# A change to a kernel

A Trainium2 kernel in raw Bass. Each change is traced through the code before it is run; then its result is given, and at the end why.

## The inputs

From the reference program:

~~~python
D_MODEL = 1024
BATCH = 1
SEQ = 512
DEPTH = 1
MEM_LEN = 256
HG_HEADS = 4
HG_KEY_DIM = 128
HG_VAL_DIM = 128
HG_KW = HG_HEADS * HG_KEY_DIM
HG_VW = HG_HEADS * HG_VAL_DIM
HG_CHUNK = 64
ATT_Q_HEADS = 8
ATT_KV_HEADS = 2
ATT_GROUP = ATT_Q_HEADS // ATT_KV_HEADS
ATT_HEAD_DIM = 64
ATT_QW = ATT_Q_HEADS * ATT_HEAD_DIM
ATT_KVW = ATT_KV_HEADS * ATT_HEAD_DIM
WINDOW = 128
ATT_BLOCK = 128
ROPE_THETA = 500000.0
ROT_DIM = ATT_HEAD_DIM // 4
MEM_HEADS = 4
MEM_HEAD_DIM = D_MODEL // MEM_HEADS
D_FF = 2816
CONV_WIDTH = 3
NORM_EPS = 1e-6
IN_SPLITS = (HG_KW, HG_KW, HG_KW, HG_VW, HG_VW, ATT_QW, ATT_KVW, ATT_KVW, D_MODEL, D_MODEL)
IN_COLS = sum(IN_SPLITS)
SPLIT_IDX = [int(c) for c in np.cumsum(IN_SPLITS)[:-1]]
CHUNK = 64
Q_BLOCK = 128
EPS = 1e-6
MLA_HEADS = 8
MLA_NOPE = 64
MLA_ROPE = 32
MLA_V = 64
MLA_Q_RANK = 384
MLA_KV_RANK = 256
ROPE_BASE = 10000.0
MLA_WIDTH = MLA_HEADS * MLA_V
DSA_HEADS = 8
DSA_HEAD_DIM = 64
DSA_WIDTH = DSA_HEADS * DSA_HEAD_DIM
def setup_inputs(seed=0):
    out = dict(first_inputs(seed))
    for name, value in second_inputs(seed + 1).items():
        if name != "x":
            out[name + "_2"] = value
    return out
def setup_inputs(seed=0):
    import zlib
    import numpy as np
    out = dict(_drawn_inputs(seed))
    spreads = {}
    factors = {'norm_mix': 4.625,
     'lower_bounds': 3.299,
     'hg_norm': 6.87,
     'attn_sink': 8.0,
     'norm_mem': 8.0,
     'norm_mem_kv': 8.0,
     'norm_ffn': 3.68,
     'conv_b': 8.0,
     'final_norm': 2.766,
     'norm_g_2': 4.432,
     'g_q_lat_2': 8.0,
     'g_kv_lat_2': 8.0}
    for name, (base, spread) in spreads.items():
        noise = np.random.default_rng([zlib.crc32(name.encode()), seed]).standard_normal(out[name].shape)
        drawn = base * np.exp(spread * noise) if base else spread * noise
        out[name] = __import__('jax').numpy.asarray(drawn.astype(out[name].dtype))
    for name, factor in factors.items():
        out[name] = (out[name] * factor).astype(out[name].dtype)
    return out
~~~

## The kernel

This version passes the check below. Parts that the changes do not touch are left out, as marked.

~~~python
from contextlib import ExitStack
import numpy as np
import concourse.bass as bass
from concourse import mybir
F32, F32R, I32 = mybir.dt.float32, mybir.dt.float32r, mybir.dt.int32
ACT = mybir.ActivationFunctionType
ALU = mybir.AluOpType
AX = mybir.AxisListType
P = 128
S = 512
ST = S // P
D = 1024
# ... lines 13 to 18 left out
HG_HEADS = 4
HG_SCALE = 128 ** -0.5
LEVELS = 7
HALF = P // 2
LQ = LEVELS * HALF
UNITS = ST + 1
# ... lines 25 to 85 left out
TURNED, _ = running([(f"head{h}", 1) for h in range(HG_HEADS)] + [("v_a", 1)] + [(f"mem{h}", 2) for h in range(MEM_HEADS)]
# ... lines 87 to 93 left out
KINDS = {
    "window": dict(heads=[0, 4, 1, 5, 2, 6, 3, 7], keys=band, per_round=8, banks=1, out="att"),
    "memory": dict(heads=list(range(MEM_HEADS)), keys=lambda i: (0, 2), per_round=4, banks=2, out="mem_out"),
    "mla": dict(heads=list(range(8)), keys=causal, per_round=8, banks=1, out="y_a"),
    "dsa": dict(heads=list(range(8)), keys=causal, per_round=8, banks=1, out="y_b"),
# ... lines 99 to 113 left out
CONST_R = [("Qf", LQ), ("Qb", LQ), ("Kf", LQ), ("Kb", LQ), ("Pf", P), ("Uf", P), ("Pb", P), ("Ub", P), ("all", P)]
# ... lines 115 to 119 left out
def build(nc, stream, xT, memT, pos, vecs, ident_d, const_r, const_a, const_d, sink_d, relb_d, gvec, outT):
    with ExitStack() as ctx:
# ... lines 122 to 155 left out
        qT = place("qT", [P, HG_HEADS, S])
        kk = place("kk", [P, 2, HG_HEADS, S])
# ... lines 158 to 287 left out
        f_made, lf_made, lf_turned, lh_made, lft_made, zero_one = (
            sem(n) for n in ("f_made", "lf_made", "lf_turned", "lh_made", "lft_made", "zero_one"))
        dec_done, exp_done, x_made, k_made = (sem(n) for n in ("dec_done", "exp_done", "x_made", "k_made"))
        kiz_made, kpz_made = sem("kiz_made"), sem("kpz_made")
        sc_done, masked, s_made = sem("sc_done"), sem("masked"), sem("s_made")
        cross_done, cross_out, o_done, o_out = (sem(n) for n in ("cross_done", "cross_out", "o_done", "o_out"))
# ... lines 294 to 333 left out
        def _(pe):
# ... lines 335 to 346 left out
                r = n_slot[0] % SPL
                n_slot[0] += 1
                pe.wait_ge(split_done, n_slot[0])
                return r
            def open_bank(g):
                if g >= 2:
                    out_of_bank(pe, g - 2)
                return bank(g % 2)
            def three(out, a, b, first, last):
                mm(out, a[0], b[0], start=first, stop=False)
                mm(out, a[0], b[1], start=False, stop=False)
                return mm(out, a[1], b[0], start=False, stop=last)
            def weight(r, j):
                return wH[:, r, P * j:P * j + P], wL[:, r, P * j:P * j + P]
            def parts(h, l, n):
                return [(h[:, k, :], l[:, k, :]) for k in range(n)]
            def project(stage, c0, n, xs, width=S, inputs=None):
                for c in range(c0, c0 + n):
                    out = open_bank(FIRST[stage] + c)[:, :width]
                    for k, x in enumerate(xs):
                        if k % BLK == 0:
                            r = open_slot()
                        if inputs is not None and c == c0:
                            pe.wait_ge(nl_made, SPLIT[inputs] + k + 1)
                        last = three(out, weight(r, k % BLK), x, k == 0, k == len(xs) - 1)
                        if k % BLK == BLK - 1 or k == len(xs) - 1:
                            last.then_inc(multiplied, 1)
            def turn_chunk(stage, raw, at, k, tiles=ST):
                out_of_bank(pe, FIRST[stage] + raw)
                out = open_bank(FIRST[stage] + at)
                for t in range(tiles):
                    cs = slice(P * t, P * t + P)
                    last = nc.tensor.transpose(out[:, cs], vraw[:, k % 2, cs], ident[:, :])
                last.then_inc(v_turned, 1)
            def values(stage, j):
                if j in RAW_AT:
                    project(stage, j, 1, n_parts)
                else:
                    c = TURN_AT.index(j)
                    turn_chunk(stage, RAW_AT[c], j, TURNED[stage] + c)
            def halves(stage, first, n_slots, k_n, xs, then=None):
                for s in range(n_slots):
                    g = FIRST[stage] + first(s)
                    r = open_slot()
                    for half in range(2):
                        out = open_bank(g + half)
                        for k in range(k_n):
                            last = three(out, weight(r, k_n * half + k), xs[k], k == 0, k == k_n - 1)
                    last.then_inc(multiplied, 1)
                    if then is not None:
                        then(s)
            def rotate(name, n, src, raw, perm):
                m = ROTATE[name] + n
                out_of_bank(pe, raw)
                if m >= 2:
                    pe.wait_ge(rot_used, m - 1)
                mm(bank(2 + m % 2), perm, src, start=True, stop=True).then_inc(rot_done, 1)
            def head_step(h, j):
                if j < 4:
                    project(f"head{h}", j, 1, n_parts, inputs="mix" if h + j == 0 else None)
                else:
                    turn_chunk(f"head{h}", 3, 4, TURNED[f"head{h}"])
            def recurrence(beside):
                def sums_of(out, d, i, m, first=True, last=True):
                    mm(out, lftH[:, d, i, :], m, start=first, stop=False)
                    return mm(out, lftL[:, d, i, :], m, start=False, stop=last)
                def turn_logs(h):
                    pe.wait_ge(lf_made, h + 1)
                    if h:
                        pe.wait_ge(exp_done, UNITS * h)
                    for d in range(2):
                        for i in range(ST):
                            cs = slice(P * i, P * i + P)
                            last = nc.tensor.transpose(bank(2 + d)[:, cs], lf[:, d, cs], ident[:, :])
# ... lines 421 to 428 stand in the diff
                        sums_of(bank(2)[:, cs], d, i, c_r("Pb" if d else "Pf"))
                        sums_of(bank(3)[:, cs], 1 - d, i, c_r("Uf" if d else "Ub"))
                        d = 0 if i >= 2 else 1
                        far = {3: 2, 0: 1}.get(i)
                        for b, dd, name in ((4, d, "Pb" if d else "Pf"), (5, 1 - d, "Uf" if d else "Ub")):
                            last = sums_of(bank(b)[:, cs], dd, i, c_r(name), last=far is None)
                            if far is not None:
                                last = sums_of(bank(b)[:, cs], dd, far, c_r("all"), first=False)
                    last.then_inc(dec_done, 1)
                def tile_decays(h, i):
                    if i == 1:
                        pe.wait_ge(cross_out, h + 1)
                    else:
                        pe.wait_ge(exp_done, UNITS * h + 1 + i)
                    for b, (d, name) in enumerate([(0, "Qf"), (1, "Qb"), (0, "Kf"), (1, "Kb")]):
                        last = sums_of(bank(2 + b)[:, :LQ], d, i, c_r(name, 0, LQ))
                    last.then_inc(dec_done, 1)
                def tile_scores(h, i):
                    n = ST * h + i
                    pe.wait_ge(x_made, UNITS * h + 2 + i)
                    if n:
                        pe.wait_ge(masked, n)
                    for l in range(LEVELS):
                        cs = slice(P * l, P * l + P)
                        mm(pair[3][:, cs], X[:, n % 2, 1, cs], X[:, n % 2, 0, cs], start=True, stop=True)
                    cs = slice(P * i, P * i + P)
                    if i == 0:
                        pe.wait_ge(k_made, h + 1)
                    mm(pair[3][:, P * LEVELS:], kfb[:, cs], qT[:, h, cs], start=True, stop=True).then_inc(sc_done, 1)
# ... lines 458 to 464 stand in the diff
                        mm(out[:, ts], E[:, b, 1, cs], E[:, b, 0, ts], start=True, stop=True)
                        far = slice(2 * P, 4 * P) if j < 2 else slice(0, 2 * P)
                        last = mm(out[:, far], E[:, b, 3, cs], E[:, b, 2, far], start=True, stop=True)
                    last.then_inc(cross_done, 1)
# ... lines 469 to 498 stand in the diff
                    if h:
                        pe.wait_ge(o_std, h)
                    mm(bank(7), ones[:, :], sq[:, h % 2, :], start=True, stop=True).then_inc(o_sum, 1)
            def attention(name, terms, value, probs, turned, beside=lambda x: None):
                kind = KINDS[name]
                units, u0, n = kind["units"], kind["first"], len(kind["units"])
                per, banks, k0 = kind["per_round"], kind["banks"], SPLIT[kind["out"]]
                def scores(x):
                    (h, i), u = units[x], u0 + x
                    a, b = kind["keys"](i)
                    if x >= 2:
                        pe.wait_ge(a_max, u - 1)
                    pairs = terms(h, i, slice(P * a, P * b))
                    for t, (w, m) in enumerate(pairs):
                        last = mm(bank(2 + u % 2)[:, :P * (b - a)], w, m, start=t == 0, stop=t == len(pairs) - 1)
                    last.then_inc(a_sc, 1)
                def turn_probs(x):
                    (h, i), u = units[x], u0 + x
                    a, b = kind["keys"](i)
                    pe.wait_ge(a_prob, u + 1)
                    if x >= 2:
                        pe.wait_ge(a_pt, u - 1)
                    for t in range(b - a):
                        cs = slice(P * t, P * t + P)
                        last = nc.tensor.transpose(bank(4 + u % 2)[:, cs], probs[:, u % 4, cs], ident[:, :])
                    last.then_inc(a_turn, 1)
                def weigh(j):
                    h = kind["heads"][j]
                    rnd = ST * j // per
                    pe.wait_ge(a_pt, u0 + ST * (j + 1))
                    ahead = 2 if banks == 1 else 1
                    if ST * j % per == 0 and rnd >= ahead:
                        pe.wait_ge(nt_made, k0 + banks * (rnd - ahead + 1))
                    for bk in range(banks):
                        out = bank(6 + (rnd % 2 if banks == 1 else bk))
                        for n_t, (t, qs) in enumerate(kind["serves"]):
                            w, rows = value(h, t, bk)
                            last = mm(out[rows, qs], w, turned[:, j % 2, t, qs], start=n_t == 0,
                                      stop=n_t == len(kind["serves"]) - 1)
                    last.then_inc(a_pv, 1)
                for x in range(n + PV_LAG):
                    if x < n:
                        scores(x)
                        beside(x)
                    if 0 <= x - TURN_LAG < n:
                        turn_probs(x - TURN_LAG)
                    y = x - PV_LAG
                    if y >= 0 and units[y][1] == ST - 1:
                        weigh(y // ST)
            def mix_step(stage, k, branch):
                if k % 4 < 2:
                    project(stage, k, 1, n_parts)
                    return
                half = k % 4 - 2
                out = open_bank(FIRST[stage] + k)
                if half == 0:
                    open_slot()
                r = (n_slot[0] - 1) % SPL
                for i in range(4):
                    last = three(out, weight(r, 4 * half + i), branch[i], i == 0, i == 3)
                if half == 1:
                    last.then_inc(multiplied, 1)
            def head_rows(h):
                return slice(64 * (h % 2), 64 * (h % 2) + 64)
            n_parts = parts(nH, nL, DC)
            pe.wait_ge(ones_set, 2)
            norm_sum("mix")
            pe.wait_ge(ld_a, 48)
            for j in range(5):
                head_step(0, j)
            pe.wait_ge(zero_one, 1)
            def head_beside(h, j):
                if h + 1 < HG_HEADS:
                    head_step(h + 1, j)
# ... lines 573 to 584 left out
            def window_terms(h, i, keys):
                rows = slice(64 * (h // 4), 64 * (h // 4) + 64)
                return [(qa[rows, h % 4, P * i:P * i + P], ka[rows, keys])]
# ... lines 588 to 621 left out
            def mem_terms(h, i, keys):
# ... lines 623 to 671 left out
            def mla_terms(h, i, keys):
                qs = slice(P * i, P * i + P)
                return [(qn[head_rows(h), h // 2, qs], kn[head_rows(h), h // 2, keys]),
                        (qp[:, h // 4, qs], kpz[:, h % 4, keys])]
# ... lines 676 to 683 left out
            def dsa_terms(h, i, keys):
                return [(qb[head_rows(h), h // 2, P * i:P * i + P], kb[head_rows(h), h // 2, keys])]
# ... lines 686 to 693 left out
        def _(act):
# ... lines 695 to 713 left out
                    A(sq[:, a % 2, :width] if c else sums[:, :width], x[:, c, :], ACT.Square).then_inc(sq_made, 1)
            def deviation(name, width=S):
                i = NORMS.index(name)
                act.wait_ge(sum_done, i + 1)
                if i:
                    act.wait_ge(r_made, i)
                A(std[:, :width], bank(7)[:, :width], ACT.Sqrt, scale=1.0 / (P * CHUNKS[name]), bias=EPS).then_inc(std_made, 1)
            def norm(name, x, ready):
                squares(name, x, ready)
                deviation(name)
            def raw_out(stage, at, k, width=S):
                copy_out(stage, at, vraw[:, k % 2, :width], lambda b: b[:, :width])
            def turned_out(stage, at, k, dst, width=S, scale=1.0, few=P):
                act.wait_ge(v_turned, k + 1)
                copy_out(stage, at, dst, lambda b: b[:, :width].rearrange("p (t k) -> p t k", k=P)[:, :, :few], scale)
            def values_out(stage, dst):
                for j in range(8):
                    if j in RAW_AT:
                        raw_out(stage, j, TURNED[stage] + RAW_AT.index(j))
                    else:
                        c = TURN_AT.index(j)
                        turned_out(stage, j, TURNED[stage] + c, dst[:, :, P * c:P * c + P])
            def high(name, c, dst, width=S):
                k = SPLIT[name] + c
                act.wait_ge(nt_made, k + 1)
                A(dst, nt[:, k % 2, :width], ACT.Copy).then_inc(nh_made, 1)
            def highs(name, dst, chunks, width=S):
                for c in range(chunks):
                    high(name, c, dst[:, c, :], width)
            def sigmoids(stage, n):
                for c in range(n):
                    b, _ = product(stage, c)
                    y = SILU[stage] + c
                    if c >= 2:
                        out_of_bank(act, FIRST[stage] + c - 2)
                    A(sgb[:, y % 2, :], b, ACT.Sigmoid).then_inc(sg_made, 1)
            def head_out(h, j):
                stage = f"head{h}"
                if j < 2:
                    b, free = product(stage, j)
                    A(kk[:, j, h, :], b, ACT.Sigmoid).then_inc(free, 1)
                elif j == 2:
                    b, _ = product(stage, j)
                    if h:
                        out_of_bank(act, FIRST[f"head{h - 1}"] + 2)
                    A(sgb[:, h % 2, :], b, ACT.Sigmoid).then_inc(sg_made, 1)
                elif j == 3:
                    raw_out(stage, 3, TURNED[stage])
                else:
                    turned_out(stage, 4, TURNED[stage], vr[:, :, P * h:P * h + P])
            def recurrence(beside):
                two = [x[:, :].rearrange("p (b t) -> p b t", b=2) for x in pair]
                def logs(h):
                    act.wait_ge(f_made, h + 1)
                    A(lf[:, :, :], lf[:, :, :], ACT.Ln).then_inc(lf_made, 1)
                def logs_high(h):
                    act.wait_ge(lf_turned, h + 1)
                    A(lftH[:, :, :, :].rearrange("p d t k -> p (d t k)"), pair[1][:, :], ACT.Copy).then_inc(lh_made, 1)
                def decays(n, width):
                    act.wait_ge(dec_done, n + 1)
                    if n >= 2:
                        act.wait_ge(x_made, n - 1)
                        if (n - 2) % UNITS == 0:
                            act.wait_ge(cross_done, (n - 2) // UNITS + 1)
                    for b in range(2):
                        last = A(E[:, n % 2, 2 * b:2 * b + 2, :width], two[1 + b][:, :, :width], ACT.Exp)
                    last.then_inc(exp_done, 1)
                def cross_copies(h):
                    act.wait_ge(cross_done, h + 1)
                    if h:
                        act.wait_ge(o_done, h)
                    for j in range(ST):
                        for a, b in ((0, P * j), (P * j + P, S)):
                            if b > a:
                                last = A(Sg[:, j, a:b], bank(2 + j)[:, a:b], ACT.Copy)
# ... lines 789 to 810 stand in the diff
                    act.wait_ge(o_out, h + 1)
                    if h >= 2:
                        act.wait_ge(o_sum, h - 1)
                    A(sq[:, h % 2, :], qT[:, h, :], ACT.Square).then_inc(o_sq, 1)
                    act.wait_ge(o_sum, h + 1)
                    A(E[:, 0, h, :], bank(7), ACT.Sqrt, scale=1.0 / P, bias=EPS).then_inc(o_std, 1)
            def attention(name, probs, turned, dst, sink=False, beside=lambda x: None):
                kind = KINDS[name]
                units, u0, n = kind["units"], kind["first"], len(kind["units"])
                per, banks = kind["per_round"], kind["banks"]
                for x in range(n + OUT_LAG + 2):
                    if x < n:
                        (h, i), u = units[x], u0 + x
                        a, b = kind["keys"](i)
                        st = stat[:, u % 4, :]
                        act.wait_ge(a_neg, u + 1)
                        if sink:
                            A(st[:, 3:4], sinks[:, h:h + 1], ACT.Exp, bias=st[:, 1:2])
                        px = probs[:, u % 4, :P * (b - a)]
                        A(px, px, ACT.Exp, bias=st[:, 1:2], accum_out=st[:, 2:3]).then_inc(a_exp, 1)
                        beside(x)
                    y = x - TURN_LAG
                    if 0 <= y < n:
                        (h, i), u = units[y], u0 + y
                        a, b = kind["keys"](i)
                        act.wait_ge(a_turn, u + 1)
                        j = y // ST
                        if i == 0 and j >= 2:
                            act.wait_ge(a_pv, kind["first_head"] + j - 1)
                        A(turned[:, j % 2, a:b, P * i:P * i + P],
                          bank(4 + u % 2)[:, :P * (b - a)].rearrange("p (t q) -> p t q", q=P), ACT.Copy).then_inc(a_pt, 1)
                    y = x - OUT_LAG - 1
                    if 0 <= y < n and y % per == per - 1:
                        for bk in range(banks):
                            c = (y // per) * banks + bk
                            high(kind["out"], c, dst[:, c, :])
            def mix_out(stage, k, sg, before=None):
                if k % 4 < 2:
                    c = 2 * (k // 4) + k % 4
                    y = 4 * (c // 2) + 2 + c % 2
                    if c >= 4:
                        out_of_bank(act, FIRST[stage] + y - 8)
                    elif before is not None:
                        out_of_bank(act, FIRST[before] + y + 8)
                    bk, free = product(stage, k)
                    A(sg[:, c % 4, :], bk, ACT.Sigmoid).then_inc(free, 1)
            def merge(stage, sg, dst, name, before):
                for k in range(16):
                    mix_out(stage, k, sg, before)
                    if k % 4 == 1 and k >= 4:
                        for c in (k // 2 - 2, k // 2 - 1):
                            high(name, c, dst[:, c, :])
                for c in (DC - 2, DC - 1):
                    high(name, c, dst[:, c, :])
            def residual(stage):
                return lambda c: out_of_bank(act, FIRST[stage] + c)
            act.dma_start(vec[:, :], vecs).then_inc(ld_vec, 16)
            act.dma_start(posi[:, :], pos.partition_broadcast(P)).then_inc(ld_pos, 16)
            act.dma_start(ident[:, :], ident_d).then_inc(ld_a, 16)
            act.dma_start(landing[:, :], const_r).then_inc(ld_r, 16)
            act.dma_start(sinks[:, :], sink_d.partition_broadcast(P)).then_inc(ld_a, 16)
            act.dma_start(cA[:, :], const_a).then_inc(ld_a, 16)
            act.wait_ge(lb_diff, 1)
            A(lbs[:, 16:32], lbs[:, 16:32], ACT.Exp).then_inc(lb_exp, 1)
            norm("mix", hT, lambda c: act.wait_ge(ld_x, 16 * DC // 2) if c == 0 else None)
            highs("mix", nH, DC)
            for j in range(5):
                head_out(0, j)
            act.wait_ge(angle_s, 1)
            A(sinA[:, :], sinA[:, :], ACT.Sin).then_inc(tables, 1)
            act.wait_ge(angle_c, 1)
            A(cosA[:, :], cosA[:, :], ACT.Sin, bias=float(np.pi / 2)).then_inc(tables, 1)
            def head_beside(h, j):
                if h + 1 < HG_HEADS:
                    head_out(h + 1, j)
# ... lines 886 to 896 left out
            attention("window", wx, wPT, attH, sink=True,
                      beside=lambda x: mix_out("rec_mix", x // 2, sgA) if x % 2 == 0 else None)
# ... lines 899 to 928 left out
            attention("memory", mx, mPT, moH, beside=mem_beside)
# ... lines 930 to 1008 left out
            attention("dsa", dx, dPT, ybH, beside=bias_beside)
# ... lines 1010 to 1019 left out
        def _(dve):
# ... lines 1021 to 1095 left out
                a = vec[:, VEC["lower"]:VEC["lower"] + 16].rearrange("p (d l h) -> p d l h", d=2, l=2)
                m = lbs[:, 0:8].rearrange("p (d h) -> p d h", d=2)
                e = lbs[:, 16:32].rearrange("p (d l h) -> p d l h", d=2, l=2)
                own(V.tensor_tensor(m, a[:, :, 0, :], a[:, :, 1, :], ALU.max))
                own(V.tensor_tensor(e[:, :, 0, :], a[:, :, 0, :], m, ALU.subtract))
                V.tensor_tensor(e[:, :, 1, :], a[:, :, 1, :], m, ALU.subtract).then_inc(lb_diff, 1)
                dve.wait_ge(lb_exp, 1)
                own(V.tensor_tensor(m, e[:, :, 0, :], e[:, :, 1, :], ALU.add))
                own(V.reciprocal(m, m))
                own(V.tensor_tensor(lbs[:, 32:40].rearrange("p (d h) -> p d h", d=2), e[:, :, 0, :], m, ALU.mult))
                own(V.tensor_scalar(lbs[:, 40:48], lbs[:, 32:40], -1.0, 1.0, ALU.mult, ALU.add))
                own(V.tensor_scalar(lbs[:, 48:56], lbs[:, 32:40], 1.0, None, ALU.subtract))
            def lb(which, d, h):
                i = 32 + 8 * which + 4 * d + h
                return lbs[:, i:i + 1]
            def recurrence():
                def forget(h):
                    for d in range(2):
                        out_of_bank(dve, FIRST[f"head{h}"] + d)
                        own(V.tensor_scalar(lf[:, d, :], kk[:, d, h, :], lb(1, d, h), lb(0, d, h), ALU.mult, ALU.add))
                    V.tensor_scalar(lf[:, :, :], lf[:, :, :], LN_FLOOR, None, ALU.max).then_inc(f_made, 1)
                def keys(h):
                    for d in range(2):
                        own(V.tensor_scalar(kk[:, d, h, :], kk[:, d, h, :], lb(2, d, h), lb(1, d, h), ALU.mult, ALU.add))
                    if h:
                        dve.wait_ge(sc_done, ST * h)
                    V.tensor_tensor(kfb[:, :], kk[:, 0, h, :], kk[:, 1, h, :], ALU.add).then_inc(k_made, 1)
                def cross(h):
                    n = UNITS * h
                    dve.wait_ge(exp_done, n + 1)
                    e = E[:, n % 2, :, :]
                    V.tensor_tensor(e[:, 0, :], e[:, 0, :], qT[:, h, :], ALU.mult)
                    V.tensor_tensor(e[:, 2, :], e[:, 2, :], qT[:, h, :], ALU.mult)
                    for b, view in ((1, "p (a two k) -> p two a k"), (3, "p (two a k) -> p two a k")):
                        for d in range(2):
                            x = e[:, b, :].rearrange(view, two=2, k=P)[:, d]
                            last = V.tensor_tensor(x, x, kk[:, d, h, :].rearrange(view, two=2, k=P)[:, d], ALU.mult)
                    last.then_inc(x_made, 1)
                def tile(h, i):
                    n, m = UNITS * h + 1 + i, ST * h + i
                    dve.wait_ge(exp_done, n + 1)
                    if m >= 2:
                        dve.wait_ge(sc_done, m - 1)
                    cs = slice(P * i, P * i + P)
                    for l in range(LEVELS):
                        c = 1 << l
                        def two(x):
                            return x.rearrange("p (b two c) -> p two b c", two=2, c=c)
                        ls, xs = slice(HALF * l, HALF * l + HALF), slice(P * l, P * l + P)
                        for kind, half, b, src in ((0, 1, 0, qT[:, h, cs]), (0, 0, 1, qT[:, h, cs]),
                                                   (1, 0, 2, kk[:, 0, h, cs]), (1, 1, 3, kk[:, 1, h, cs])):
                            last = V.tensor_tensor(two(X[:, m % 2, kind, xs])[:, half],
                                                   E[:, n % 2, b, ls].rearrange("p (b c) -> p b c", c=c),
                                                   two(src)[:, half], ALU.mult)
                    last.then_inc(x_made, 1)
                def select(h, i):
                    m = ST * h + i
                    dve.wait_ge(sc_done, m + 1)
                    if m:
                        dve.wait_ge(s_made, m)
                    V.tensor_tensor(lev[:, :, :], pair[3][:, :].rearrange("p (l t) -> p l t", l=8),
                                    c_a("level", 0, 8 * P).rearrange("p (l t) -> p l t", l=8),
                                    ALU.mult).then_inc(masked, 1)
                    dve.wait_ge(masked, m + 1)
                    if h and i == 0:
                        dve.wait_ge(o_done, h)
                    V.tensor_reduce(Sg[:, i, P * i:P * i + P], lev[:, :, :].rearrange("p l t -> p t l"),
                                    AX.X, ALU.add).then_inc(s_made, 1)
                def logs_low(h):
                    dve.wait_ge(lh_made, h + 1)
                    V.tensor_tensor(lftL[:, :, :, :].rearrange("p d t k -> p (d t k)"), pair[1][:, :],
                                    lftH[:, :, :, :].rearrange("p d t k -> p (d t k)").bitcast(F32),
                                    ALU.subtract).then_inc(lft_made, 1)
                def queries(h):
                    dve.wait_ge(sg_made, SILU["q_r"] + h + 1)
# ... lines 1171 to 1199 stand in the diff
                    V.scalar_tensor_tensor(out=qT[:, h, :], in0=qT[:, h, :], scalar=vcol("hg_norm", h), in1=E[:, 0, h, :],
                                           op0=ALU.mult, op1=ALU.mult).then_inc(o_norm, 1)
            def rotary_angles():
                dve.wait_ge(ld_pos, 16)
                own(V.tensor_copy(ang[:, :], posi[:, :]))
                own(V.tensor_scalar(ang[:, :], ang[:, :], vcol("inv_freq", 0), None, ALU.mult))
                pi = float(np.float32(3.1415925))
                for out, shift, lo, hi, done in ((sinA, 0.0, -pi, pi, angle_s),
                                                 (cosA, 0.25, -1.5 * np.pi + 1e-6, 0.5 * np.pi - 1e-6, angle_c)):
                    own(V.tensor_scalar(turn[:, :], ang[:, :], 1.0 / TWO_PI, shift, ALU.mult, ALU.add))
                    own(V.tensor_scalar(turn[:, :], turn[:, :], ROUND, None, ALU.add))
                    own(V.tensor_scalar(turn[:, :], turn[:, :], ROUND, None, ALU.subtract))
                    src = ang
                    for part in (PI_A, PI_B, PI_C):
                        own(V.scalar_tensor_tensor(out=out[:, :], in0=turn[:, :], scalar=-part, in1=src[:, :],
                                                   op0=ALU.mult, op1=ALU.add))
                        src = out
                    V.tensor_scalar(out[:, :], out[:, :], lo, hi, ALU.max, ALU.min).then_inc(done, 1)
            def attention(name, x_buf, scale, mask, hi, lo, bias=None, sink=False, gate=None,
                          beside=lambda x: None):
                kind = KINDS[name]
                units, u0, n = kind["units"], kind["first"], len(kind["units"])
                per, banks = kind["per_round"], kind["banks"]
                def row_max(x):
                    (h, i), u = units[x], u0 + x
                    a, b = kind["keys"](i)
                    w, st = P * (b - a), stat[:, u % 4, :]
                    dve.wait_ge(a_sc, u + 1)
                    if x >= 4:
                        dve.wait_ge(a_turn, u - 3)
                    sx, src, by = x_buf[:, u % 4, :w], bank(2 + u % 2)[:, :w], scale
                    if bias is not None:
                        own(V.scalar_tensor_tensor(out=sx, in0=src, scalar=scale, in1=bias(h, i),
                                                   op0=ALU.mult, op1=ALU.add))
                        src, by = sx, 1.0
                    V.tensor_tensor_reduce(out=sx, in0=src, in1=mask(i), scale=by, scalar=LOWEST, op0=ALU.add,
                                           op1=ALU.max, accum_out=st[:, 0:1]).then_inc(a_max, 1)
                    dve.wait_ge(a_max, u + 1)
                    if sink:
                        V.tensor_scalar(st[:, 1:2], st[:, 0:1], sinks[:, h:h + 1], -1.0, ALU.max, ALU.mult).then_inc(a_neg, 1)
                    else:
                        V.tensor_scalar(st[:, 1:2], st[:, 0:1], -1.0, None, ALU.mult).then_inc(a_neg, 1)
                def normalise(x):
                    (h, i), u = units[x], u0 + x
                    a, b = kind["keys"](i)
                    px, st = x_buf[:, u % 4, :P * (b - a)], stat[:, u % 4, :]
                    dve.wait_ge(a_exp, u + 1)
                    total = st[:, 2:3]
                    if sink:
                        own(V.tensor_tensor(st[:, 4:5], st[:, 2:3], st[:, 3:4], ALU.add))
                        total = st[:, 4:5]
                    own(V.reciprocal(st[:, 5:6], total))
                    V.tensor_scalar(px, px, st[:, 5:6], None, ALU.mult).then_inc(a_prob, 1)
                for x in range(n + OUT_LAG + 3):
                    if x < n:
                        row_max(x)
                    if 0 <= x - NORM_LAG < n:
                        normalise(x - NORM_LAG)
                    if x < n:
                        beside(x)
                    y = x - OUT_LAG
                    if 0 <= y < n and y % per == per - 1:
                        rnd = y // per
                        for bk in range(banks):
                            c = rnd * banks + bk
                            out = open_split(kind["out"], c)
                            dve.wait_ge(a_pv, kind["first_head"] + y // ST + 1)
                            src = bank(6 + (rnd % 2 if banks == 1 else bk))
                            if gate is None:
                                V.tensor_copy(out, src).then_inc(nt_made, 1)
                            else:
                                V.tensor_tensor(out, src, gate[:, c, :], ALU.mult).then_inc(nt_made, 1)
                    y = x - OUT_LAG - 2
                    if 0 <= y < n and y % per == per - 1:
# ... lines 1274 to 1324 left out
            attention("window", wx, ATT_SCALE, band_mask, attH, attL, sink=True,
                      beside=lambda x: first_branch("rec_mix", x // 8, sgA, mtA) if x % 8 == 6 else None)
# ... lines 1327 to 1436 left out
def level_constants():
    out = {n: np.zeros((P, LQ), np.float32) for n in ("Qf", "Qb", "Kf", "Kb")}
# ... lines 1439 to 1499 left out
def weight_stream(a):
# ... lines 1501 to 1539 left out
    for h in range(HG_HEADS):
# ... lines 1541 to 1550 left out
def feature_vectors(a):
# ... lines 1552 to 1557 left out
    lower = a["lower_bounds"].reshape(2, 2, HG_HEADS, P).transpose(3, 0, 1, 2).reshape(P, 16)
# ... lines 1559 to 1586 left out
~~~

## The check

Each version is built for the chip and then run in the instruction-level simulator with its race detector on. The run must end, and the outputs must be finite and agree with the reference within bounds. A version can fail by a data race, a semaphore race, a deadlock, NaN or inf, wrong values, a read of memory that it has not written, or a refusal by the build. The simulator fills memory that was never written with NaN and refuses most reads of bytes that still belong to an earlier tile.

## Change 1, to the kernel above

~~~diff
--- before.py
+++ after.py
@@ -421,8 +421,6 @@
                     last.then_inc(lf_turned, 1)
                 def cross_decays(h):
                     pe.wait_ge(lft_made, h + 1)
-                    if h:
-                        pe.wait_ge(o_out, h)
                     for i in range(ST):
                         cs = slice(P * i, P * i + P)
                         d = 0 if i % 2 else 1
@@ -458,7 +456,10 @@
                 def cross_scores(h):
                     b = (UNITS * h) % 2
                     pe.wait_ge(x_made, UNITS * h + 1)
-                    pe.wait_ge(exp_done, UNITS * h + 2)
+                    if h:
+                        pe.wait_ge(o_out, h)
+                    else:
+                        pe.wait_ge(exp_done, 2)
                     for j in range(ST):
                         out, cs, t = bank(2 + j), slice(P * j, P * j + P), j ^ 1
                         ts = slice(P * t, P * t + P)
@@ -469,30 +470,34 @@
                 def output(h):
                     pe.wait_ge(cross_out, h + 1)
                     pe.wait_ge(s_made, ST * (h + 1))
-                    if h + 1 < HG_HEADS:
-                        pe.wait_ge(lft_made, h + 2)
+                    pe.wait_ge(exp_done, UNITS * (h + 1) + (2 if h + 1 < HG_HEADS else 0))
                     for j in range(ST):
                         last = mm(bank(2), vr[:, j, P * h:P * h + P], Sg[:, j, :], start=j == 0, stop=j == ST - 1)
                     last.then_inc(o_done, 1)
                 turn_logs(0)
+                cross_decays(0)
+                tile_decays(0, 0)
                 for h in range(HG_HEADS):
-                    cross_decays(h)
+                    more = h + 1 < HG_HEADS
                     beside(h, 0)
-                    tile_decays(h, 0)
-                    beside(h, 1)
-                    beside(h, 2)
                     cross_scores(h)
                     tile_scores(h, 0)
                     tile_decays(h, 1)
-                    beside(h, 3)
+                    beside(h, 1)
                     tile_decays(h, 2)
                     tile_scores(h, 1)
+                    beside(h, 2)
                     tile_decays(h, 3)
                     tile_scores(h, 2)
+                    if more:
+                        turn_logs(h + 1)
+                    beside(h, 3)
+                    tile_scores(h, 3)
+                    if more:
+                        cross_decays(h + 1)
                     beside(h, 4)
-                    if h + 1 < HG_HEADS:
-                        turn_logs(h + 1)
-                    tile_scores(h, 3)
+                    if more:
+                        tile_decays(h + 1, 0)
                     output(h)
                 for h in range(HG_HEADS):
                     pe.wait_ge(o_sq, h + 1)
@@ -789,22 +794,26 @@
                     last.then_inc(cross_out, 1)
                 logs(0)
                 logs_high(0)
+                decays(0, S)
+                decays(1, LQ)
                 for h in range(HG_HEADS):
-                    n = UNITS * h
-                    decays(n, S)
-                    decays(n + 1, LQ)
-                    for j in range(3):
-                        beside(h, j)
+                    n, more = UNITS * h, h + 1 < HG_HEADS
+                    beside(h, 0)
                     cross_copies(h)
                     decays(n + 2, LQ)
+                    beside(h, 1)
+                    decays(n + 3, LQ)
+                    decays(n + 4, LQ)
+                    if more:
+                        logs(h + 1)
+                        logs_high(h + 1)
+                    beside(h, 2)
                     beside(h, 3)
-                    decays(n + 3, LQ)
-                    if h + 1 < HG_HEADS:
-                        logs(h + 1)
-                    decays(n + 4, LQ)
+                    if more:
+                        decays(n + UNITS, S)
                     beside(h, 4)
-                    if h + 1 < HG_HEADS:
-                        logs_high(h + 1)
+                    if more:
+                        decays(n + UNITS + 1, LQ)
                     act.wait_ge(o_done, h + 1)
                     A(qT[:, h, :], bank(2), ACT.Copy).then_inc(o_out, 1)
                 for h in range(HG_HEADS):
@@ -1171,29 +1180,31 @@
                     b, free = product(f"head{h}", 2)
                     V.scalar_tensor_tensor(out=qT[:, h, :], in0=b, scalar=HG_SCALE, in1=sgb[:, h % 2, :],
                                            op0=ALU.mult, op1=ALU.mult).then_inc(free, 1)
-                forget(0)
-                queries(0)
-                keys(0)
-                logs_low(0)
-                for h in range(HG_HEADS):
+                def start(h):
+                    keys(h)
                     out_of_bank(dve, FIRST[f"head{h}"] + 2)
                     cross(h)
                     tile(h, 0)
+                forget(0)
+                queries(0)
+                logs_low(0)
+                start(0)
+                for h in range(HG_HEADS):
+                    more = h + 1 < HG_HEADS
                     tile(h, 1)
                     select(h, 0)
-                    if h + 1 < HG_HEADS:
-                        queries(h + 1)
                     tile(h, 2)
+                    if more:
+                        forget(h + 1)
                     select(h, 1)
-                    if h + 1 < HG_HEADS:
-                        forget(h + 1)
                     tile(h, 3)
                     select(h, 2)
-                    if h + 1 < HG_HEADS:
+                    if more:
                         logs_low(h + 1)
+                        queries(h + 1)
                     select(h, 3)
-                    if h + 1 < HG_HEADS:
-                        keys(h + 1)
+                    if more:
+                        start(h + 1)
                 for h in range(HG_HEADS):
                     dve.wait_ge(o_std, h + 1)
                     own(V.reciprocal(E[:, 0, h, :], E[:, 0, h, :]))
~~~

### Trace

1. The diff, hunk by hunk.
- PE `cross_decays`: drops `o_out >= h`. Touches banks 2-5.
- PE `cross_scores`: for h > 0 waits `o_out >= h` in place of `exp_done >= 5h+2`; h = 0 keeps `exp_done >= 2`. Banks 2-5, E.
- PE `output`: waits `exp_done >= 5(h+1)+2` (20 for the last head) instead of `lft_made`. Bank 2.
- PE loop: `cross_decays(h+1)` and `tile_decays(h+1, 0)` move ahead of `output(h)`; `turn_logs(h+1)` goes after `tile_scores(h, 2)`; the `beside` calls move.
- ACT loop: the same pipelining. `logs`/`logs_high(h+1)` follow `decays(n+4)`, and `decays(n+5)` and `decays(n+6)` come before the `o_done` wait.
- DVE: `start(h)` = keys, cross, tile 0. `forget`, `logs_low` and `queries` of h+1 move.

2. Startup. PE runs `turn_logs(0)`, `cross_decays(0)` (`lft_made >= 1`), then `tile_decays(0, 0)` (`exp_done >= 1`). DVE gives `forget(0)`, `queries(0)`, `logs_low(0)`, then keys. The initial `head_step(0, 4)` needs the bank of step 2 freed by `queries(0)`, which precedes `logs_low(0)`. ACT runs decays(0) and decays(1) with no `x_made` wait. `cross_scores(0)` then has `x_made >= 1` and `exp_done >= 2`. It starts.

3. Middle of head 0 (n = 0). ACT `cross_copies(0)` needs `cross_done 1`. PE `tile_scores(0, 0)` needs `x_made 2`, from tile(0,0) in `start(0)`. `tile_decays(0, 1)` needs `cross_out 1`. decays(2) needs `dec_done 3`, `x_made 1`, `cross_done 1`. PE beside 1 is `project`, and ACT beside 1 follows decays(2). `tile_decays(0, 2)` waits `exp_done 3`; decays(3) waits `dec_done 4`, `x_made 2`. `tile_scores(0, 1)` waits `x_made 3` and `masked 1`, from tile(0,1) and select(0,0), in that DVE order. No cycle here.

4. Does ACT running decays(4), logs(1) and logs_high(1) before its beside 2 block PE? PE beside(0,2) is `project("head1", 2, ...)`. Its `open_bank` waits only for head1's step 0 bank, freed by ACT beside 0. PE then does `tile_decays(0, 3)` (`exp_done 4`), giving `dec_done 5`; decays(4) also needs `x_made 3`. `tile_scores(0, 2)` needs `x_made 4`, `masked 2`. DVE `forget(1)` before select(0,1) needs head1 banks 0 and 1, freed by ACT besides 0 and 1, both before decays(3). `turn_logs(1)` needs `lf_made 2`, from `f_made 2`, and `exp_done 5`. All are upstream, so logs_high(1) gets `lf_turned 2`.

5. Tail of head 0. PE beside 3 needs head1 step 1 freed. `tile_scores(0, 3)` needs `x_made 5`, `masked 3`, from tile(0,3) and select(0,2). `cross_decays(1)` needs `lft_made 2`: logs_low(1) follows select(0,2) and needs `lh_made 2`. decays(5) needs `dec_done 6`, `x_made 4`. PE beside 4 is `turn_chunk`: it needs the step 3 bank copied (ACT beside 3, before decays(5)) and the step 2 bank freed by queries(1). That needs `sg_made` from ACT beside 2. DVE has queries(1) before select(0,3) and before the wait on `exp_done 6`, so nothing loops.
`tile_decays(1, 0)` waits `exp_done 6`; decays(6) waits `dec_done 7`, `x_made 5`. `output(0)` waits `cross_out 1`, `s_made 4`, `exp_done 7`, all made before ACT waits `o_done 1`. DVE `start(1)` needs `sc_done 4` and `exp_done 6` and 7, and follows select(0,3).

6. Is bank 2 overwritten while the earlier output is unread? `cross_decays(h+1)` now runs before `output(h)`. The previous occupant, `output(h-1)`, was evacuated before `cross_scores(h)` passed `pe.wait_ge(o_out, h)`. For h+1 = 1 there is none. After `output(h)`, the next writer of bank 2 is `cross_scores(h+1)`, held by `o_out >= h+1`. That line covers the removed wait.

7. Banks 3-5 in `cross_scores(h+1)`, where the `exp_done` wait went: decays(5(h+1)+1) reads them. PE itself waited `exp_done >= 5(h+1)+2` in `output(h)`, an earlier PE instruction. `output` writing bank 2 is guarded by the same line. `cross_decays(h+1)` over banks 2-3 follows `lft_made`, incremented after both ACT and DVE read them; banks 4-5 follow `exp_done 5(h+1)` in `turn_logs`.

8. E slots. decays(5) writes slot 1, last used by unit 3 (tile 2): `x_made >= 4`. decays(6) writes slot 0, used by unit 4: `x_made >= 5`. decays(7) writes slot 1, read by `cross_scores(1)` (unit 5): (7-2)%5 = 0 adds `cross_done >= 2`. That matches.

9. Moved reads and writes of lf and lft. `forget(h+1)` overwrites lf; its last reader, the head h transposes, is ordered by `lf_turned` to `lh_made` to DVE's logs_low(h). `logs_high(h+1)` overwrites lftH after `lf_turned h+2`; PE's matmuls of `tile_decays(h, 3)` precede those transposes, and the Trainium skill's page TensorE: Matmul & The Clock Gate says matmuls start and complete in program order. lftL follows `lh_made`.

10. qT, kk, kfb, Sg. `queries(h+1)` writes its own head and precedes `cross(h+1)`, with `out_of_bank(dve, FIRST[...] + 2)` between as completion wait. `keys` ends its kk writes in `own` and waits `sc_done 4h` before kfb. `tile_scores(h, 0)` waits `k_made h+1`. Select of tile 0 still waits `o_done h` before Sg; `output(h-1)` needs only select(h-1,3), which comes before. ACT's write of qT[:, h] follows `o_done`, hence all scores.

11. Last trip, h = 3. `output(3)` waits `exp_done >= 20`, the exact total. The `beside(3, j)` bodies are left out. On PE, beside 2 sits before `tile_decays(3, 3)`; on ACT it sits after decays(19). If PE's beside(3, 2) waited on ACT's beside(3, 2), the two would lock. With one or two banks per step, as every printed step has, PE needs only earlier steps. The deciding lines are not shown, so this stays a risk without a finding. Besides 1, 3 and 4 stand in matching places on both engines, and beside 0 needs only earlier work.

12. After the loop, bank 7 is written after `s_made 16` was waited in `output(3)`, so select has read it. The Sqrt into E slot 0 follows `x_made 20`, through PE.

13. Weighing. No printed line leaves an access unordered, and the chain closes for heads 0, 1 and 3. The riskiest new access is `cross_decays(h+1)` and `tile_decays(h+1, 0)` writing bank 2 before `output(h)`; it is closed by `pe.wait_ge(o_out, h)` in `cross_scores` and the `exp_done` wait in `output`. The residual doubt is a hang in the unseen beside(3, 2). The forecast is a pass.

Verdict before the run: it passes the check (chance of passing: 85 in 100).

### Result

The version passed the check.

## Why change 1 passed

A near version deadlocked:

~~~text
DeadlockException: Deadlock detected!
simulate(): machine quiescent with 16 timeline(s) still parked — deadlock:
  Core 0: PE waits for ACT, ACT waits for PE.
  The program has branches, so an instruction said to be still to come may never run.
  Core 0: PE is stuck at I-411 (Matmult, kernel.py:379): freed0 (Sem107) is 1 and must be >= 2. ACT I-7950 (Activation, kernel.py:712) would add 1, but comes 1 instruction after I-7949, where ACT is stuck; 126 more instructions would add to it.
[cut]
~~~

From that version to this one:

~~~diff
--- before.py
+++ after.py
@@ -1187,6 +1187,6 @@
                     tile(h, 0)
                 forget(0)
+                queries(0)
                 logs_low(0)
-                queries(0)
                 start(0)
                 for h in range(HG_HEADS):
~~~

The place most easily broken is the DVE start. Before the recurrence PE runs `head_step(0, j)` for j = 0 to 4. Step 4 is `turn_chunk`, whose `open_bank` needs step 2's bank freed. The printed line that frees it is in `queries(0)`: `V.scalar_tensor_tensor(...).then_inc(free, 1)`. Only afterwards does PE reach `turn_logs(0)`, which gives `lf_turned`; ACT's `logs_high(0)` needs that, and DVE's `logs_low(0)` waits on `lh_made`. This version calls `queries(0)` before `logs_low(0)`, so the chain is acyclic.

The near version swapped the two. PE stuck at a Matmult with `freed0` at 1 and 2 required fits that transpose: step 0 freed, step 2 not. ACT's stuck I-7949 is likely the `v_turned` wait of `turned_out`, and I-7950 the copy that would free step 4. The message prints only PE and ACT; DVE at `logs_low(0)` is likely the missing link, in the cut part. The rule comes from the code: each engine takes its waits in program order.

For the pipelining itself, `pe.wait_ge(o_out, h)` in `cross_scores` and the new `exp_done` wait in `output` keep bank 2 apart.

On a chip. No chip run of this version is shown, and a pass in the simulator leaves that open.

The trace in hindsight. The forecast was right. Step 2 decided it: `head_step(0, 4)` needs the bank "freed by queries(0), which precedes logs_low(0)", the exact order that the near version broke. Step 13 did not name it as the riskiest place.

Step 1 is false in saying that `logs_low` of h+1 moves: it stays between `select(h, 2)` and `select(h, 3)`, a context line in the diff; only `forget` and `queries` of h+1 move. Nothing later rests on it.

Step 10 is false in "`output(h-1)` needs only select(h-1,3)": it also waits `cross_out >= h` and `exp_done >= 5h+2`. The latter needs `decays(5h+1)`, hence `x_made >= 5h`, which `tile(h-1, 3)` supplies, so no cycle arises.

Step 11 rested on the left-out `beside(3, j)` bodies; the pass settles that doubt for the simulator. Step 13's "closes for heads 0, 1 and 3" was therefore not proved for head 3 on the page.

To carry over. When an engine's prologue in a multi-engine pipeline is reordered, list what the other engines must still finish before the loop, here PE's `head_step(0, 4)`, and check that the call freeing its bank comes before any wait that depends on PE going further.
